# A change to a kernel

A Trainium2 kernel in Tile. Each change is traced through the code before it is run; then its result is given, and at the end why.

## The inputs

From the reference program:

~~~python
D_MODEL = 1024
BATCH = 1
SEQ = 512
DEPTH = 2
HEAD_DIM = 64
A_Q_HEADS = 8
A_KV_HEADS = 2
A_BLOCK = 128
WINDOW = 128
ROPE_THETA = 10000.0
B_HEADS = 8
GRID_W = 64
NA_MAX_KH = 8
NA_KW = 16
NA_QBLOCK_W = 16
NA_SPAN_W = 2 * NA_KW
A_Q_DIM = A_Q_HEADS * HEAD_DIM
A_KV_DIM = A_KV_HEADS * HEAD_DIM
B_DIM = B_HEADS * HEAD_DIM
ATTN_IN = A_Q_DIM + 2 * A_KV_DIM + 3 * B_DIM
ATTN_OUT = A_Q_DIM + B_DIM
SSM_D_INNER = 2 * D_MODEL
SSM_HEAD_DIM = 64
SSM_HEADS = SSM_D_INNER // SSM_HEAD_DIM
SSM_GROUPS = 8
SSM_STATE = 128
SSM_CONV = 5
SSM_CHUNK = 128
SSM_CONV_DIM = SSM_D_INNER + 2 * SSM_GROUPS * SSM_STATE
SSM_IN = SSM_D_INNER + SSM_CONV_DIM + 2 * SSM_HEADS
D_FF = 4 * D_MODEL
DN_ALPHA = (2 * DEPTH) ** 0.25
DN_BETA = (8 * DEPTH) ** -0.25
LN_EPS = 1e-5
RMS_EPS = 1e-5
NEG_INF = -1e30
N_ATTN_LAYERS = (DEPTH + 1) // 2
N_SSM_LAYERS = DEPTH // 2
kernel_name = "hybrid_window_natten_ssd_encoder"
_drawn_inputs = setup_inputs
def setup_inputs(seed: int = 0) -> dict:
    key = jax.random.key(seed)
    ks = jax.random.split(key, 20)
    f32 = jnp.float32
    nrm = lambda k, shp, sc: jax.random.normal(k, shp, f32) * sc
    dt0 = jnp.exp(jax.random.uniform(ks[9], (N_SSM_LAYERS, 2 * SSM_HEADS), f32,
                                     jnp.log(1e-3), jnp.log(1e-1)))
    return {
        "x": nrm(ks[0], (BATCH, SEQ, D_MODEL), 1.0),
        "attn_w_in": nrm(ks[1], (N_ATTN_LAYERS, D_MODEL, ATTN_IN), D_MODEL ** -0.5),
        "attn_sink": nrm(ks[2], (N_ATTN_LAYERS, A_Q_HEADS), 1.0),
        "attn_rpb": nrm(ks[3], (N_ATTN_LAYERS, B_HEADS, 2 * NA_MAX_KH - 1, 2 * NA_KW - 1), 0.1),
        "attn_w_out": nrm(ks[4], (N_ATTN_LAYERS, ATTN_OUT, D_MODEL), ATTN_OUT ** -0.5 * DN_BETA),
        "ssm_w_in": nrm(ks[5], (N_SSM_LAYERS, D_MODEL, SSM_IN), D_MODEL ** -0.5),
        "ssm_conv_w": nrm(ks[6], (N_SSM_LAYERS, SSM_CONV, SSM_CONV_DIM), SSM_CONV ** -0.5),
        "ssm_conv_b": nrm(ks[7], (N_SSM_LAYERS, SSM_CONV_DIM), 0.02),
        "ssm_dt_bias": dt0 + jnp.log(-jnp.expm1(-dt0)),
        "ssm_A_log": jnp.log(jax.random.uniform(ks[10], (N_SSM_LAYERS, 2, SSM_HEADS), f32, 1.0, 16.0)),
        "ssm_D": 1.0 + nrm(ks[11], (N_SSM_LAYERS, SSM_HEADS), 0.05),
        "ssm_norm_w": 1.0 + nrm(ks[12], (N_SSM_LAYERS, SSM_D_INNER), 0.05),
        "ssm_w_out": nrm(ks[13], (N_SSM_LAYERS, SSM_D_INNER, D_MODEL), SSM_D_INNER ** -0.5 * DN_BETA),
        "mlp_w1": nrm(ks[14], (DEPTH, D_MODEL, D_FF), D_MODEL ** -0.5),
        "mlp_w2": nrm(ks[15], (DEPTH, D_FF, D_MODEL), D_FF ** -0.5 * DN_BETA),
        "ln1_g": 1.0 + nrm(ks[16], (DEPTH, D_MODEL), 0.05),
        "ln1_b": nrm(ks[17], (DEPTH, D_MODEL), 0.02),
        "ln2_g": 1.0 + nrm(ks[18], (DEPTH, D_MODEL), 0.05),
        "ln2_b": nrm(ks[19], (DEPTH, D_MODEL), 0.02),
    }
def setup_inputs(seed=0):
    import zlib
    import numpy as np
    out = dict(_drawn_inputs(seed))
    spreads = {}
    factors = {'attn_sink': 8.0,
     'attn_rpb': 8.0,
     'ssm_conv_b': 5.224,
     'ssm_D': 6.158,
     'ssm_norm_w': 3.328}
    for name, (base, spread) in spreads.items():
        noise = np.random.default_rng([zlib.crc32(name.encode()), seed]).standard_normal(out[name].shape)
        drawn = base * np.exp(spread * noise) if base else spread * noise
        out[name] = __import__('jax').numpy.asarray(drawn.astype(out[name].dtype))
    for name, factor in factors.items():
        out[name] = (out[name] * factor).astype(out[name].dtype)
    return out
~~~

## The kernel

This version passes the check below. Parts that the changes do not touch are left out, as marked.

~~~python
from contextlib import ExitStack
import numpy as np
import concourse.bass as bass
import concourse.tile as tile
from concourse import mybir
from concourse._compat import with_exitstack
F32 = mybir.dt.float32
F32R = mybir.dt.float32r
AF = mybir.ActivationFunctionType
ALU = mybir.AluOpType
PSUM = bass.MemoryType.PSUM
DRAM = bass.MemoryType.DRAM
P = 128
T = 512
D = 1024
NT = T // P
KD = D // P
NEG = -1.0e30
ALPHA = 4.0 ** 0.25
LN_EPS = 1e-5
RMS_EPS = 1e-5
QSCALE = 0.125
# ... lines 23 to 29 stand in the diff
_INS = [
    "x", "xT", "w_att", "w_vb", "w_ao", "w_dt", "w_ssm", "w_so", "w_m1", "w_m2",
    "rpb", "sink", "ln", "conv_w", "conv_b", "dt_bias", "a_log", "d_skip", "norm_w",
    "c_ident", "c_cos", "c_sin", "c_amask", "c_nmask", "c_trif", "c_trib", "c_dmask",
]
class Weights:
    def __init__(self, nc, pool, sources, ahead, in_order):
# ... lines 37 to 44 left out
        self.at = 0
    def prepare(self, after=(), between=None):
        if self.at >= len(self.sources):
            return
        nc = self.nc
        src = self.sources[self.at]
        wide = self.wide_from <= self.at < self.wide_until and (self.at - self.wide_from) % (4 + self.extra) < self.extra
        pool = self.pools[1 if wide else 0]
        self.at += 1
        n = src.shape[1]
        raw = pool.tile([P, 1024], F32, name="w_raw")
        if self.lent:
            hi, lo = self.lent.pop(0)
        else:
            hi = pool.tile([P, 1024], F32R, name="w_hi")
            lo = pool.tile([P, 1024], F32R, name="w_lo")
        eng = nc.gpsimd if self.at - 1 in ON_POOL else nc.vector
        for cols in (slice(0, n),) if between is None else (slice(0, n // 2), slice(n // 2, n)):
            nc.sync.dma_start(out=raw[:, cols], in_=src[:, cols])
            split = [nc.scalar.activation(hi[:, cols], raw[:, cols], AF.Copy),
                     eng.tensor_tensor(lo[:, cols], raw[:, cols], hi[:, cols].bitcast(F32), op=ALU.subtract)]
            for ins in split:
                for first in after:
                    if first.ins.engine == ins.ins.engine:
                        self.in_order(ins, first)
            if between is not None:
                between()
        self.ready.append((hi, lo))
    def widen(self, pool, extra, n):
        self.extra = extra
        self.pools = [self.pools[0], pool]
        self.wide_from = self.at + 4 - len(self.ready)
        self.wide_until = self.at - len(self.ready) + n
    def pop(self):
        return self.ready.pop(0) if self.ready else self.next()
    def next(self, after=()):
        while len(self.ready) < self.ahead + 1 and self.at < len(self.sources):
            self.prepare(after)
        return self.ready.pop(0)
class Slots:
    def __init__(self, pool):
        self.pool = pool
    def hi(self, dtype=F32R):
        return self.pool.tile([P, KD, T], dtype, name="hi")
    def lo(self, dtype=F32R):
        return self.pool.tile([P, KD, T], dtype, name="lo")
# ... lines 91 to 93 left out
def tile_encoder_trunk(ctx: ExitStack, tc: tile.TileContext, a: dict, out: bass.AP, stop=None):
    nc = tc.nc
    PE, ACT, DVE, POOL = nc.tensor, nc.scalar, nc.vector, nc.gpsimd
    const = ctx.enter_context(tc.tile_pool(name="const", bufs=1))
    slots_a = Slots(ctx.enter_context(tc.tile_pool(name="slots_a", bufs=1)))
    slots_b = Slots(ctx.enter_context(tc.tile_pool(name="slots_b", bufs=1)))
    w_pool = ctx.enter_context(tc.tile_pool(name="w", bufs=4))
# ... lines 101 to 129 left out
    weights = Weights(nc, w_pool, sources, 3, in_order)
# ... lines 131 to 136 left out
    with tc.tile_pool(name="xload", bufs=KD) as xload:
# ... lines 138 to 142 left out
        ks = iter(range(KD))
        weights.prepare(between=lambda: load_x(next(ks)))
# ... lines 145 to 174 left out
    def split3(ps, lhs_h, lhs_l, rhs_h, rhs_l, first, last):
        PE.matmul(ps, lhs_h, rhs_h, start=first, stop=False)
        PE.matmul(ps, lhs_h, rhs_l, start=False, stop=False)
        PE.matmul(ps, lhs_l, rhs_h, start=False, stop=last)
    def project(ps, chunk, xh, xl, cols=slice(0, T), m=P):
        wh = chunk[0][:, :KD * m].rearrange("p (k m) -> p k m", k=KD)
        wl = chunk[1][:, :KD * m].rearrange("p (k m) -> p k m", k=KD)
        for k in range(KD):
            split3(ps[:m, cols], wh[:, k, :], wl[:, k, :], xh[k][:, cols], xl[k][:, cols],
                   k == 0, k == KD - 1)
    def project_steps(ps, chunk, xh, xl):
        for k in range(KD):
            split3(ps, chunk[0][:, k * P:k * P + P], chunk[1][:, k * P:k * P + P], xh[k], xl[k],
                   k == 0, k == KD - 1)
            yield
    def run(steps):
        for _ in steps:
            pass
    def split_out(src, hi, lo):
        ACT.activation(hi, src, AF.Copy)
        return DVE.tensor_tensor(lo, src, hi.bitcast(F32), op=ALU.subtract)
    def sweep_lead(yh, yl, banks, chunks, n, first=0):
        for c in range(first, first + chunks):
            wh, wl = weights.next()
            for kk in range(2):
                k = 2 * c + kk
                while len(yh) <= k:
                    yield
                for t in range(NT):
                    ts = slice(t * P, t * P + P)
                    split3(banks[t], yh[k][:, ts], yl[k][:, ts],
                           wh[:, kk * 512:kk * 512 + 512], wl[:, kk * 512:kk * 512 + 512],
                           k == 0, k == n - 1)
                    yield
    class Main:
        def __init__(self, stack, li, load_from, x_slots, h_slots):
            self.x_slots, self.h_slots = x_slots, h_slots
            self.res_pool = stack.enter_context(tc.tile_pool(name=f"res{li}", bufs=1))
            self.tmp = stack.enter_context(tc.tile_pool(name=f"lntmp{li}", bufs=2))
            self.lnp = stack.enter_context(tc.tile_pool(name=f"lnp{li}", bufs=1))
            self.bank = banks_of(stack, {"b": 2, "t": 2})
            self.res = [self.res_pool.tile([P, D], F32, name=f"res{t}") for t in range(NT)]
            for t in range(NT):
                nc.sync.dma_start(out=self.res[t], in_=load_from[t * P:(t + 1) * P, :])
        def more_weights(self, bufs, n):
            self.w2_ctx = tc.tile_pool(name="w2", bufs=bufs)
            weights.widen(self.w2_ctx.__enter__(), bufs, n)
        def fewer_weights(self):
            self.w2_ctx.__exit__(None, None, None)
        def load_ln(self, row):
            self.g = self.lnp.tile([P, D], F32, name="ln_g")
# ... lines 226 to 232 stand in the diff
                    between()
                cols = slice(hf * 512, hf * 512 + 512)
                lead = n if hf == 0 else n - 8
                if hf == 0 and begun is not None:
                    banks = begun
                else:
                    banks = [mm_bank() if hf == 0 else self.bank("t" if n > 8 and t < 2 else "b") for t in range(NT)]
                    for _ in sweep_lead(yh, yl, banks, lead // 2, n):
                        pass
                tail = [weights.pop() if c else weights.next() for c in range((n - lead) // 2)]
# ... lines 243 to 252 stand in the diff
                    if tail:
                        ts = slice(t * P, t * P + P)
                        for c, (wh, wl) in enumerate(tail):
                            for kk in range(2):
                                k = lead + 2 * c + kk
                                wc = slice(kk * 512, kk * 512 + 512)
                                split3(banks[t], yh[k][:, ts], yl[k][:, ts], wh[:, wc], wl[:, wc],
                                       k == 0, k == n - 1)
                    self.drain(r, banks[t], scale_res)
                    if finish is not None:
                        if t == 0:
                            self.stats = self.lnp.tile([P, NT, 6], F32, name="stats")
                        DVE.bn_stats(self.stats[:, t, :], r)
                    if tail:
                        weights.prepare()
        def drain(self, r, ps, scale_res):
            if scale_res:
# ... lines 270 to 277 stand in the diff
                pieces = 2 if t == NT - 1 and lead == 0 else 1
                w = 512 // pieces
                stats = self.tmp.tile([P, 1 + pieces, 6], F32, name=f"stats{pieces}")
                for p in range(pieces):
# ... lines 282 to 289 stand in the diff
                            wc = slice(kk * 512 + p * w, kk * 512 + p * w + w)
                            split3(ps, yh[k][:, ts], yl[k][:, ts], wh[:, wc], wl[:, wc],
# ... lines 292 to 304 stand in the diff
            neg = self.tmp.tile([P, 1], F32, name="neg")
            ve = self.tmp.tile([P, 1], F32, name="ve")
            DVE.tensor_scalar(ve, mv[:, 1:2], LN_EPS, None, op0=ALU.add)
            DVE.tensor_scalar(neg, mv[:, 0:1], -1.0, None, op0=ALU.mult)
            rstd = self.tmp.tile([P, 1], F32, name="rstd")
            POOL.tensor_tensor(rstd, ve, half, op=ALU.pow)
            halves = [slice(hf * 512, hf * 512 + 512) for hf in range(2)]
            us = [self.tmp.tile([P, 512], F32, name="ln_u") for _ in halves]
            for u, cols in zip(us, halves):
                DVE.scalar_tensor_tensor(u, self.res[t][:, cols], neg, self.g[:, cols],
# ... lines 315 to 322 stand in the diff
        def transpose(self, t):
            ts = slice(t * P, t * P + P)
            for kk in range(KD // 4):
                ks = slice(kk * 4, kk * 4 + 4)
                ps = self.bank("t")
                for j in range(4):
# ... lines 329 to 338 stand in the diff
                for i in range(n):
# ... lines 340 to 345 stand in the diff
        def mlp(self, layer, ends):
            xh, xl = rows_of(self.xT[0]), rows_of(self.xT[1])
            hh, hl = rows_of(self.h_slots.hi()), rows_of(self.h_slots.lo())
            def act(ps, i):
                r = self.tmp.tile([P, T], F32, name="relu")
                s = self.tmp.tile([P, T], F32, name="sq")
                ACT.activation(r, ps, AF.Relu)
                ACT.activation(hh[i], r, AF.Square)
                DVE.tensor_tensor(s, r, r, op=ALU.mult)
                DVE.tensor_tensor(hl[i], s, hh[i].bitcast(F32), op=ALU.subtract)
            for q in range(4):
# ... lines 357 to 361 left out
                for i in range(first, 8):
                    ps = mm_bank()
                    project(ps, weights.next(), xh, xl)
                    act(ps, i)
                if q == 3:
                    self.load_ln(2 * layer + 1)
                self.sweep(hh, hl, q == 0, **(ends if q == 3 else {}))
        def overlapped(self, then=None):
            def finish(t):
                if t == 0:
# ... lines 372 to 378 stand in the diff
        bank = banks_of(stack, {"o": 1, "s": 2, "t": 1})
        cos = ap.tile([P, T], F32)
        sin = ap.tile([P, T], F32)
        amask = ap.tile([P, 384], F32)
        nmask = ap.tile([P, 3, 32], F32)
# ... lines 384 to 390 left out
        DVE.tensor_scalar(nsink, sink, -1.0, None, op0=ALU.mult)
        def rope(ps):
            sw = wk.tile([P, T], F32, name="sw", bufs=1)
            for q, s in enumerate((1, 0, 3, 2)):
                ACT.activation(sw[32 * q:32 * q + 32, :], ps[32 * s:32 * s + 32, :], AF.Copy)
            r = wk.tile([P, T], F32, name="rot", bufs=1)
            DVE.tensor_tensor(r, ps, cos, op=ALU.mult)
            POOL.tensor_tensor(sw, sw, sin, op=ALU.mult)
            DVE.tensor_tensor(r, r, sw, op=ALU.add)
            return r
        def stack_q(src):
            res = []
            for e in range(2):
# ... lines 404 to 406 left out
                ACT.activation(st[s, :], src[s, :], AF.Copy, scale=QSCALE)
                DVE.scalar_tensor_tensor(st[o, :], src[s, :], QSCALE, st[s, :].bitcast(F32),
                                         op0=ALU.mult, op1=ALU.subtract)
                res.append(st)
            return res
        def stack_k(src, e, kh, kl):
            s = slice(64 * e, 64 * e + 64)
            o = slice(64 - 64 * e, 128 - 64 * e)
            ACT.activation(kh[s, :], src[s, :], AF.Copy)
            ACT.activation(kh[o, :], src[s, :], AF.Copy)
            DVE.tensor_tensor(kl[s, :], src[s, :], kh[s, :].bitcast(F32), op=ALU.subtract)
            DVE.tensor_tensor(kl[o, :], src[s, :], kh[s, :].bitcast(F32), op=ALU.subtract)
            return kh, kl
        def proj(ps):
            return project_steps(ps, weights.next(), xh, xl)
        vb_d = dram.tile([T, 512], F32, name="vb_d")
        banks = [mm_bank() for _ in range(NT)]
        for c in range(4):
            wh, wl = weights.next()
            for kk in range(2):
                k = 2 * c + kk
                for t in range(NT):
                    ts = slice(t * P, t * P + P)
                    split3(banks[t], xh[k][:, ts], xl[k][:, ts],
# ... lines 431 to 489 left out
        class UnitA:
# ... lines 491 to 494 left out
            def scores(self):
# ... lines 496 to 510 left out
                hs = slice(2 * self.pair, 2 * self.pair + 2)
# ... lines 512 to 549 left out
        class UnitB:
            def __init__(self, pair, j, env):
                self.pair, self.j, self.env = pair, j, env
            def scores(self):
# ... lines 554 to 566 left out
                for e in range(2):
                    es = slice(256 * e, 256 * e + 256)
                    DVE.tensor_tensor_reduce(
                        s[:, es], s_ps[:, es], env["bias"][e][NA_TYPE[j]].rearrange("p r c -> p (r c)"),
                        1.0, NEG, ALU.add, ALU.max, rm[:, e:e + 1])
                DVE.tensor_scalar(nm, rm, -1.0, None, op0=ALU.mult)
# ... lines 573 to 577 left out
                POOL.tensor_tensor(s_v, s_v, bc(rc.unsqueeze(2), [P, 2, 256]), op=ALU.mult)
                self.s = s
            def turn(self):
# ... lines 581 to 584 left out
                ACT.activation(self.pt, t_ps, AF.Copy)
                yield
                yield
# ... lines 588 to 602 left out
        envs = [{} for _ in range(8)]
        preparations = [prepare_a(i // 2, envs[i]) if i % 2 == 0 else prepare_b(i // 2, envs[i])
                        for i in range(8)]
        yh, yl = [], []
        oh, ol = [], []
        begun = {}
        def first_sweep():
            begun["banks"] = [mm_bank() for _ in range(NT)]
# ... lines 611 to 627 stand in the diff
            p = i // 4
            if i % 4 == 0 and p < 8:
                if p + 2 < 8:
                    if filler is not None:
                        run(filler)
                    filler = preparations[p + 2]
                elif p == 6:
                    run(filler)
                    filler = first_sweep()
            def fill(slot):
                for _ in range(int(rates[p][4 * (i % 4) + slot])):
                    next(filler, None)
# ... lines 640 to 642 left out
            if 0 <= i - lag < len(units):
                for slot, _ in enumerate(units[i - lag].turn()):
# ... lines 645 to 648 left out
            if 0 <= i - lag - 1 < len(units):
                o_ps = units[i - lag - 1].values()
                if o_ps is not None:
                    if not yh:
                        oh, ol = rows_of(slots_b.hi()), rows_of(slots_b.lo())
                    h1, h2 = oh[len(yh)], ol[len(yh)]
                    split_out(o_ps, h1, h2)
                    yh.append(h1)
                    yl.append(h2)
            fill(3)
        run(filler)
        return yh, yl, begun["banks"]
    def flat(t):
        return t.rearrange("p c h -> p (c h)")
    def step_sizes(main, ps):
        u_h = main.tmp.tile([P, T], F32, name="relu")
        ACT.activation(u_h[:64, :], ps[:64, :], AF.Identity, bias=dtb)
        dps = main.bank("t")
# ... lines 667 to 670 left out
        DVE.scalar_tensor_tensor(e, u, -1.0, u, op0=ALU.mult, op1=ALU.max)
        pin(ACT.activation(e, e, AF.Exp, scale=-1.0))
        DVE.tensor_scalar(w, e, 1.0, None, op0=ALU.add)
        d = main.tmp.tile([P, T], F32, name="sq")[:, :256]
        DVE.scalar_tensor_tensor(d, w, -1.0, e, op0=ALU.add, op1=ALU.subtract)
        DVE.reciprocal(e, w)
        DVE.tensor_tensor(d, d, e, op=ALU.mult)
        pin(ACT.activation(w, w, AF.Ln))
        DVE.tensor_tensor(w, w, d, op=ALU.subtract)
        DVE.scalar_tensor_tensor(w, u, 0.0, w, op0=ALU.max, op1=ALU.add)
        DVE.tensor_scalar(flat(ac_tok), w, 1.0e-37, None, op0=ALU.max)
        pin(ACT.activation(flat(ac_tok), flat(ac_tok), AF.Ln))
        DVE.tensor_tensor(wdec, dt_tok, bc(an.unsqueeze(1), [P, NT, 64]), op=ALU.mult)
# ... lines 684 to 688 left out
    def ssd(stack, main, banks, finish):
        xh, xl = rows_of(main.xT[0]), rows_of(main.xT[1])
        late = stack.enter_context(tc.tile_pool(name="ssdl", bufs=2))
# ... lines 692 to 724 left out
        def conv(ps, i, name, bufs):
            acc = wk.tile([P, T], F32, name=name, bufs=bufs)
            ACT.activation(acc, ps, AF.Identity, bias=cb_[:, i:i + 1], scale=cw[:, i, 2:3])
            for k, lo_o, lo_i, n in ((0, 2, 0, T - 2), (1, 1, 0, T - 1), (3, 0, 1, T - 1), (4, 0, 2, T - 2)):
                DVE.scalar_tensor_tensor(acc[:, lo_o:lo_o + n], ps[:, lo_i:lo_i + n], cw[:, i, k:k + 1],
                                         acc[:, lo_o:lo_o + n], op0=ALU.mult, op1=ALU.add)
            return acc
        full = [P, NT, P]
        y_tiles = []
        tiles = {}
        at = [0]
        tasks = []
        def due():
            while tasks and tasks[0][0] <= at[0]:
                tasks.pop(0)[2]()
        def later(step, fn):
            tasks.append((step, len(tasks) and max(t[1] for t in tasks) + 1, fn))
            tasks.sort(key=lambda t: t[:2])
        def fill_to(n):
            while at[0] < n:
                due()
                next(steps, None)
                at[0] += 1
# ... lines 748 to 750 left out
        def convolved(i, name, bufs, key):
            ps = mm_bank()
            yield from project_steps(ps, weights.next(), xh, xl)
            tiles[key] = conv(ps, i, name, bufs)
        def spare():
            def pairs(name, bufs, n):
                return [wk.tile([P, T], F32R, name=name, bufs=bufs) for _ in range(n)]
            yield pairs("bt", 2, 1) + pairs("ct", 2, 1)
            yield pairs("xs", 4, 2)
            for _ in range(2):
                t = wk.tile([P, 2, T], F32R, name="r", bufs=2)
                yield t[:, 0, :], t[:, 1, :]
            for _ in range(1):
                t = wk.tile([P, 2, T], F32R, name="tb", bufs=2)
                yield t[:, 0, :], t[:, 1, :]
            yield pairs("e", 6, 2)
            yield pairs("z", 2, 2)
            yield [late.tile([P, T], F32R, name="m", bufs=3) for _ in range(2)]
        def gate(g, j, ps):
            z = wk.tile([P, T], F32, name="z", bufs=2)
# ... lines 771 to 778 stand in the diff
                zs = [banks[3]] if g == 0 else []
                for j in range(len(zs), 2):
                    zs.append(mm_bank())
                    yield from project_steps(zs[j], weights.next(), xh, xl)
                for j in range(2):
                    later(base + (0 if g == 0 else 33 if g < G - 1 else 2 + 6 * j), lambda g=g, j=j, ps=zs[j]: gate(g, j, ps))
                if g == 0:
                    for j in range(2):
                        yield from convolved(j, "xs", 4, ("x", 0, j))
                        later(at[0] + 6, lambda j=j: silu(("x", 0, j)))
                    yield from convolved(17, "bt", 2, ("b", 1))
                    yield from convolved(25, "ct", 2, ("c", 1))
                if g + 1 < G:
                    for n in "bc":
                        later(base + (41 if g == 0 else 34), lambda n=n, g=g: silu((n, g + 1)))
# ... lines 794 to 800 stand in the diff
            hf = 4 * g + h
            v = {}
            def loads():
                v["r"] = wk.tile([P, 2, T], F32, name="r", bufs=2)
                for d in range(2):
                    nc.sync.dma_start(out=v["r"][:, d, :],
                                      in_=ac_d[32 * d + hf:32 * d + hf + 1, :].partition_broadcast(P))
            def masks():
                v["x"] = wk.tile([P, 2, NT, P], F32, name="tb", bufs=2)
                POOL.tensor_tensor(v["x"], v["r"].rearrange("p d (c l) -> p d c l", c=NT),
                                   bc(dmask.unsqueeze(2), [P, 2, NT, P]), op=ALU.add)
            def exps(d, c):
                pin(ACT.activation(v["x"][:, d, c, :], v["x"][:, d, c, :], AF.Exp,
                                   bias=ac_tok[:, c, 32 * d + hf:32 * d + hf + 1]))
            def sums():
                es[g, h] = wk.tile([P, NT, P], F32, name="e", bufs=6)
                POOL.tensor_tensor(es[g, h], v["x"][:, 0], v["x"][:, 1], op=ALU.add)
            later(load, loads)
            later(mask, masks)
            for i in range(8):
                later(exp + i // 2, lambda i=i: exps(i // NT, i % NT))
            later(total, sums)
        def decay_rows(g, j, load, exp):
            r2 = []
            def loads():
                r2.append(late.tile([P, 2, 384], F32, name="r2", bufs=3))
                for d in range(2):
                    for q in range(2):
                        row = 32 * d + 4 * g + 2 * j + q
                        c0 = P - P * d
                        nc.sync.dma_start(out=r2[0][64 * q:64 * q + 64, d, :],
                                          in_=ac_d[row:row + 1, c0:c0 + 384].partition_broadcast(64))
            def exps():
                pin(ACT.activation(r2[0], r2[0], AF.Exp))
                rs[g, j] = r2[0]
            later(load, loads)
            later(exp, exps)
        def to_tok(src, name, dve=False):
# ... lines 839 to 844 left out
            else:
                ACT.activation(t.rearrange("p c f -> p (c f)"), ps, AF.Copy)
            return t
        def scaled(g, ys):
# ... lines 849 to 853 left out
            DVE.tensor_tensor(qs[0], qs[0], qs[1], op=ALU.add)
            yield
            sps = bank("aux")
            if g + 1 < G:
# ... lines 858 to 861 left out
                ACT.activation(sums, sps[:, :P], AF.Copy)
                yield
# ... lines 864 to 870 left out
            rstd = late.tile([P, NT], F32, name="rstd", bufs=2)
            DVE.tensor_scalar(rstd, sums, 1.0 / 256.0, RMS_EPS, op0=ALU.mult, op1=ALU.add)
            POOL.tensor_tensor(rstd, rstd, bc(half, [P, NT]), op=ALU.pow)
            row = late.tile([P, T], F32, name="q1", bufs=1)
            yield
            if g + 1 < G:
                tps = bank("aux")
                PE.transpose(tps[:NT, :P], rstd, ident)
                rt = late.tile([P, T], F32, name="q0", bufs=1)[:NT, :P]
                ACT.activation(rt, tps[:NT, :P], AF.Copy)
                nc.sync.dma_start(out=rs_d[g].rearrange("(c l) -> c l", c=NT), in_=rt)
                nc.sync.dma_start(out=row, in_=rs_d[g:g + 1, :].partition_broadcast(P))
                yield
            else:
                wide = late.tile([P, NT, P], F32, name="q0", bufs=1)
                ACT.activation(wide, bc(rstd.unsqueeze(2), full), AF.Copy)
# ... lines 887 to 889 left out
            for j, y in enumerate(ys):
                DVE.scalar_tensor_tensor(y, y, nw[:, 2 * g + j:2 * g + j + 1], row, op0=ALU.mult, op1=ALU.mult)
            y_tiles.extend(ys)
        y_big = slots_b.hi(F32), slots_b.lo(F32)
        steps = stream()
        for i, (col, name) in enumerate(((16, "bt"), (24, "ct"))):
            tiles[name[0], 0] = conv(banks[1 + i], col, name, 2)
        for name in "bc":
            later(3, lambda name=name: silu((name, 0)))
        fill_to(12)
        dt_sums()
        later(30, dt_exps)
        for g in range(G):
            o = 16 + 48 * g
# ... lines 904 to 915 stand in the diff
            n = 4 if g in (1, G - 1) else 0
            for h in range(2):
                p = o + 5 * h + n
                decay_inner(g, 2 + h, o - 7 + 4 * h, p, p + 6, p + 11)
                if g + 1 < G:
                    decay_inner(g + 1, h, p + 7, p + 12, p + 17, p + 22)
            if g + 1 < G:
                decay_rows(g + 1, 0, o + 20, o + 31)
        ys = None
# ... lines 925 to 932 stand in the diff
                m = late.tile([P, NT, P], F32, name="m", bufs=3)
                DVE.tensor_tensor(m, cb, es.pop((g, h)), op=ALU.mult)
                ms.append(m)
            def weighted(j, d):
                t = late.tile([P, 3, 2, 64], F32, name=f"xw{j}{d}", bufs=1)
                hd = 32 * d + 4 * g + 2 * j
                DVE.tensor_tensor(t, x_tok[j][:, d:d + 3, :].rearrange("p c (h e) -> p c h e", h=2),
                                  bc(wdec[:, d:d + 3, hd:hd + 2].unsqueeze(3), [P, 3, 2, 64]), op=ALU.mult)
                xw[j, d] = t
            def from_states(j, d):
# ... lines 943 to 950 left out
                DVE.tensor_tensor(r[:, d, :], ops_[:, :384], r[:, d, :], op=ALU.mult)
            def within(j):
                yps = bank("y")
                for c in range(NT):
                    cs = slice(c * P, c * P + P)
                    for e in range(2):
                        PE.matmul(yps[64 * e:64 * e + 64, cs], x_tok[j][:, c, 64 * e:64 * e + 64],
                                  ms[2 * j + e][:, c, :], start=True, stop=True)
                y = y_big[g // 4][:, 2 * (g % 4) + j, :]
                DVE.scalar_tensor_tensor(y, xs[j], dsk[:, 2 * g + j:2 * g + j + 1], yps,
                                         op0=ALU.mult, op1=ALU.add)
                r = rs.pop((g, j))
                POOL.tensor_tensor(y[:, P:], y[:, P:], r[:, 0, :], op=ALU.add)
                POOL.tensor_tensor(y[:, :384], y[:, :384], r[:, 1, :], op=ALU.add)
                def gated(g=g):
                    DVE.tensor_tensor(y, y, tiles.pop(("z", g, j)), op=ALU.mult)
                later(at[0] + 5, gated)
                return y
            if g > 0:
                norm = scaled(g - 1, ys)
                later(o + 7, lambda norm=norm: next(norm))
            wait()
            bt, ct = tiles.pop(("b", g)), tiles.pop(("c", g))
# ... lines 974 to 979 left out
            wait()
# ... lines 981 to 983 left out
            xw = {}
            ms = []
            for j in range(2):
                wait()
                xs.append(tiles.pop(("x", g, j)))
# ... lines 989 to 998 stand in the diff
                ps = bank("aux")
                for d in range(2):
                    c = s if d == 0 else 3 - s
                    for j in range(2):
                        PE.matmul(ps[:, d * 256 + j * P:d * 256 + j * P + P], b_tok[:, c, :],
# ... lines 1004 to 1007 left out
                if s == 0:
                    ACT.activation(pf, ps, AF.Copy)
                else:
                    POOL.tensor_tensor(pv, prev[-1],
                                       bc(cdec[:, s - 1, :, 4 * g:4 * g + 4].unsqueeze(3), [P, 2, 4, 64]),
                                       op=ALU.mult)
                    DVE.tensor_tensor(pf, pf, ps, op=ALU.add)
# ... lines 1015 to 1024 stand in the diff
            from_states(0, 1)
# ... lines 1026 to 1031 stand in the diff
            from_states(1, 1)
            wait()
            ys.append(within(1))
        norm = scaled(G - 1, ys)
        fill_to(at[0] + 7)
        next(norm)
        fill_to(at[0] + 6)
        next(norm)
        fill_to(at[0] + 5)
        run(norm)
        fill_to(at[0] + 80)
        run(steps)
        return y_tiles
    def out_rows(t):
        return out[t * P:(t + 1) * P, :]
    def store_halves(main, t):
        for hf in range(2):
            cols = slice(hf * 512, hf * 512 + 512)
            nc.sync.dma_start(out=out_rows(t)[:, cols], in_=main.res[t][:, cols])
    def body():
        with ExitStack() as st:
            yh, yl, begun = attention(st)
# ... lines 1054 to 1060 stand in the diff
                main.fewer_weights()
                return
            main.sweep(yh, yl, True, begun=begun, **main.overlapped())
            if stop == "mlp0":
                main.mlp(0, {"finish": lambda t: nc.sync.dma_start(out=out_rows(t), in_=main.res[t])})
                main.fewer_weights()
                return
            main.mlp(0, main.overlapped(
                lambda t: nc.sync.dma_start(out=x2_d[t * P:(t + 1) * P, :], in_=main.res[t])))
            banks = main.first_tiles(4, (64, P, P, P),
                                     lambda i, ps: step_sizes(main, ps[0]) if i == 1 else None)
            main.fewer_weights()
        yh, yl = [], []
        begun = []
        def split_y(y, pool_hi, pool_lo):
            split_out(y, pool_hi, pool_lo)
# ... lines 1077 to 1089 stand in the diff
                ys = ssd(st, main, banks, first_sweep)
        with ExitStack() as st:
            main = Main(st, 1, x2_d, slots_b, slots_a)
            main.load_ln(2)
            main.more_weights(1, 9)
            yp = tc.tile_pool(name="yh", bufs=1)
            ypool = yp.__enter__()
# ... lines 1097 to 1104 stand in the diff
                main.sweep(yh, yl, True, lambda t: nc.sync.dma_start(out=out_rows(t), in_=main.res[t]), begun)
                yp.__exit__(None, None, None)
                main.fewer_weights()
                return
            def lend():
                free = [t.rearrange("p (c k) n -> p c (k n)", k=2) for t in (slots_a.hi(), slots_a.lo())]
                return [(free[0][:, i, :], free[1][:, i, :]) for i in range(4)]
            main.sweep(yh, yl, True, begun=begun, between=split_again, lend=lend, **main.overlapped())
            yp.__exit__(None, None, None)
            main.fewer_weights()
            main.more_weights(4, 64)
            main.mlp(1, {"finish": lambda t: store_halves(main, t)})
            main.fewer_weights()
# ... lines 1118 to 1151 left out
def _layout(v):
# ... lines 1153 to 1157 left out
    cols = [wi[:, 512:640], wi[:, 640:768], wi[:, 0:512]]
# ... lines 1159 to 1168 left out
    cols = [wb[0], wc[0], wz[0], wx[0], wb[1], wc[1], wx[1]]
# ... lines 1170 to 1211 left out
~~~

## The check

Each version is built for the chip and then run in the instruction-level simulator with its race detector on. The run must end, and the outputs must be finite and agree with the reference within bounds. A version can fail by a data race, a semaphore race, a deadlock, NaN or inf, wrong values, a read of memory that it has not written, or a refusal by the build. The simulator fills memory that was never written with NaN and refuses most reads of bytes that still belong to an earlier tile. Tile gives a tile its slot at its first write; tiles of one tag take their slots in the order in which the code first writes them, while other ready work may be reordered; a deadlock over slots is found when the kernel is built.

## Change 1, to the kernel above

~~~diff
--- before.py
+++ after.py
@@ -23,7 +23,7 @@
 ON_POOL = (50, 79, 82, 86, 87, 88, 90, 91, 92, 95, 119, 121, 127, 129, 138, 139, 140, 141, 143, 147, 150, 151, 153, 154, 160, 161, 163, 167, 168, 171, 179)
 G = 8
 E = mybir.EngineType
-SO_ORDER = tuple(range(1, 9)) + (0,) + tuple(range(9, 16))
+SO_ORDER = tuple(range(2, 10)) + (0, 1) + tuple(range(10, 16))
 NA_START = (0, 8, 24, 32)
 NA_TYPE = (0, 1, 1, 2)
 NA_OFF = (16, 8, 0)
@@ -226,7 +226,7 @@
             self.b = self.lnp.tile([P, D], F32, name="ln_b")
             nc.sync.dma_start(out=self.g, in_=a["ln"][2 * row:2 * row + 1, :].partition_broadcast(P))
             nc.sync.dma_start(out=self.b, in_=a["ln"][2 * row + 1:2 * row + 2, :].partition_broadcast(P))
-        def sweep(self, yh, yl, scale_res, finish=None, begun=None, within=None, between=None, lend=None):
+        def sweep(self, yh, yl, scale_res, finish=None, begun=None, ends=False, between=None, lend=None):
             n = len(yh)
             for hf in range(2):
                 if hf == 1 and between is not None:
@@ -243,10 +243,8 @@
                 if hf == 1 and finish is not None:
                     if lend is not None:
                         weights.lent = lend()
-                    for _ in range(4):
-                        weights.prepare()
                     with tc.manual_schedule(engines={E.PE, E.Activation, E.DVE, E.Pool}):
-                        self.last_half(yh, yl, banks, tail, lead, n, scale_res, finish, within)
+                        self.last_half(yh, yl, banks, tail, lead, n, scale_res, finish, ends)
                     continue
                 for t in range(NT):
                     r = self.res[t][:, cols]
@@ -270,8 +268,7 @@
                 self.drained = DVE.scalar_tensor_tensor(r, r, ALPHA, ps, op0=ALU.mult, op1=ALU.add)
             else:
                 DVE.tensor_tensor(r, r, ps, op=ALU.add)
-        def last_half(self, yh, yl, banks, tail, lead, n, scale_res, finish, within):
-            left = iter(())
+        def last_half(self, yh, yl, banks, tail, lead, n, scale_res, finish, ends):
             for t in range(NT):
                 ts = slice(t * P, t * P + P)
                 r = self.res[t][:, 512:]
@@ -282,8 +279,11 @@
                     pc = slice(p * w, p * w + w)
                     ps = (self.bank("b") if p else banks[t])[:, pc]
                     for c, (wh, wl) in enumerate(tail):
-                        if t == NT - 1 and within is not None and c == (0, 2)[pieces == 1] and p == pieces - 1:
-                            within()
+                        if ends and t == 2 and c == 2:
+                            self.transpose(0)
+                        if ends and t == 3 and c == (0, 2)[pieces == 1] and p == pieces - 1:
+                            self.transpose(1)
+                            weights.prepare()
                             run(left)
                         for kk in range(2):
                             k = lead + 2 * c + kk
@@ -292,13 +292,15 @@
                                    k == 0, k == n - 1)
                     self.drain(r[:, pc], ps, scale_res)
                     DVE.bn_stats(stats[:, 1 + p, :], r[:, pc])
-                if t == 2 and within is not None:
-                    self.transpose(0)
+                if t == 3:
+                    weights.prepare()
                 DVE.tensor_copy(stats[:, 0, :], self.stats[:, t, :])
                 left = self.norm(t, stats, finish)
                 next(left)
-                if t != 2 or within is None:
+                if t != 2 or not ends:
                     run(left)
+                if t in (0, 3):
+                    weights.prepare()
         def norm(self, t, stats, finish):
             mv = self.tmp.tile([P, 2], F32, name="mv")
             DVE.bn_aggr(mv, stats)
@@ -315,8 +317,8 @@
                                          op0=ALU.add, op1=ALU.mult)
             yield
             for u, cols in zip(us, halves):
-                self.last = DVE.scalar_tensor_tensor(self.res[t][:, cols], u, rstd, self.b[:, cols],
-                                                     op0=ALU.mult, op1=ALU.add),
+                DVE.scalar_tensor_tensor(self.res[t][:, cols], u, rstd, self.b[:, cols],
+                                         op0=ALU.mult, op1=ALU.add)
             finish(t)
         def new_xT(self):
             self.xT = self.x_slots.hi(), self.x_slots.lo()
@@ -329,10 +331,12 @@
                     k = kk * 4 + j
                     PE.transpose(ps[:, j * P:j * P + P], self.res[t][:, k * P:k * P + P], ident)
                 ps_v = ps.rearrange("p (j t) -> p j t", j=4)
-                split_out(ps_v, self.xT[0][:, ks, ts], self.xT[1][:, ks, ts])
+                hi, lo = self.xT[0][:, ks, ts], self.xT[1][:, ks, ts]
+                self.turned = (ACT.activation(hi, ps_v, AF.Copy),
+                               DVE.tensor_tensor(lo, ps_v, hi.bitcast(F32), op=ALU.subtract))
         def first_tiles(self, n, m=P, then=None):
             xh, xl = rows_of(self.xT[0]), rows_of(self.xT[1])
-            chunks = [weights.next(self.last) for i in range(n)]
+            chunks = [weights.pop() for i in range(n)]
             banks = [mm_bank() for _ in range(n)]
             ms = m if isinstance(m, tuple) else (m,) * n
             for hf in range(2):
@@ -340,6 +344,9 @@
                     project(banks[i], chunks[i], xh, xl, slice(hf * 256, hf * 256 + 256), ms[i])
                     if hf == 0 and i in (1, 2):
                         self.transpose(i + 1)
+                    if hf == 0 and i == 2:
+                        for _ in range(3):
+                            weights.prepare(self.turned)
                     if hf == 1 and then is not None:
                         then(i, banks)
             return banks
@@ -372,7 +379,7 @@
                     self.new_xT()
                 if then is not None:
                     then(t)
-            return {"finish": finish, "within": lambda: self.transpose(1)}
+            return {"finish": finish, "ends": True}
     def attention(stack):
         ap = stack.enter_context(tc.tile_pool(name="att", bufs=1))
         wk = stack.enter_context(tc.tile_pool(name="attw", bufs=2))
@@ -611,17 +618,17 @@
             begun["gen"] = sweep_lead(yh, yl, begun["banks"], 4, 8)
             yield from begun["gen"]
         run(preparations[0])
+        run(preparations[1])
         v_ps = bank("s")
         for c in range(NT):
             PE.transpose(v_ps[:, c * P:c * P + P], vaT[:, c * P:c * P + P], ident)
         ACT.activation(va.rearrange("p c d -> p (c d)"), v_ps, AF.Copy)
-        run(preparations[1])
         units = []
         for i in range(8):
             units += [(UnitA if i % 2 == 0 else UnitB)(i // 2, n, envs[i]) for n in range(4)]
         filler = None
         lag = 2
-        rates = ("0000221020000001", "2002002200202121", "0000112000002011", "1010100024110140",
+        rates = ("2000201010000002", "2002002200202121", "0000112000002011", "1010100024110140",
                  "1010001010010201", "0100411101003103", "2000100014101201", "1202111000000310",
                  "032230112224")
         for i in range(len(units) + lag + 1):
@@ -771,8 +778,11 @@
             pin(ACT.activation(z, ps, AF.Silu))
             tiles["z", g, j] = z
         def stream():
+            sweep = finish(y_tiles, spare())
             for g in range(G):
                 base = 16 + 48 * g
+                if g == G - 1:
+                    later(base, lambda: next(sweep))
                 if 0 < g < G - 1:
                     yield from convolved(16 + g + 1, "bt", 2, ("b", g + 1))
                     yield from convolved(24 + g + 1, "ct", 2, ("c", g + 1))
@@ -794,7 +804,7 @@
                     for j in range(2):
                         yield from convolved(2 * (g + 1) + j, "xs", 4, ("x", g + 1, j))
                         later(base + (38, 46)[j], lambda j=j, g=g: silu(("x", g + 1, j)))
-            yield from finish(y_tiles, spare())
+            yield from sweep
         es = {}
         rs = {}
         def decay_inner(g, h, load, mask, exp, total):
@@ -904,12 +914,12 @@
             if g == 0:
                 for h, at_steps in enumerate(((14, 20, 31, 36), (15, 23, 35, 40), (25, 37, 40, 45), (26, 41, 45, 50))):
                     decay_inner(0, h, *at_steps)
-                decay_rows(0, 0, 30, 47)
-                decay_rows(0, 1, 31, 48)
+                decay_rows(0, 0, 30, 40)
+                decay_rows(0, 1, 31, 44)
                 decay_inner(1, 0, 38, 46, 50, 56)
                 decay_inner(1, 1, 42, 51, 64, 69)
                 decay_rows(1, 0, 55, 69)
-                decay_rows(1, 1, 60, 69)
+                decay_rows(1, 1, 62, 70)
                 continue
             if g > 1:
                 decay_rows(g, 1, o - 6, o + (20 if g == G - 1 else 1))
@@ -925,8 +935,9 @@
         for g in range(G):
             o = 16 + 48 * g
             times = iter([o + n for n in (
-                (0, 5, 8, 16, 28, 29, 30, 32, 35, 36, 39, 41, 42, 44, 46, 48) if g == 0 else
-                (0, 0, 3, 5, 12, 16, 18, 19, 22, 27, 30, 31, 35, 39, 40, 45))])
+                (0, 5, 8, 17, 29, 30, 31, 32, 32, 36, 37, 39, 40, 41, 42, 45) if g == 0 else
+                (0, 0, 3, 5, 15, 16, 19, 21, 25, 27, 28, 31, 32, 34, 35, 38) if g == G - 1 else
+                (0, 0, 4 if g == 1 else 3, 6 if g == 1 else 5, 18, 19, 22, 28, 30, 30, 31, 35, 38, 39, 40, 45))])
             def wait():
                 fill_to(next(times))
             def inner(h):
@@ -989,10 +1000,6 @@
                 x_tok.append(to_tok(xs[j], f"xtok{j}"))
                 for d in range(2):
                     later(max(at[0] + 1, 31), lambda j=j, d=d: weighted(j, d))
-            for _ in range(2):
-                wait()
-                if g > 0:
-                    next(norm)
             prev = []
             for s in range(3):
                 wait()
@@ -1015,10 +1022,10 @@
                 prev.append(pv)
             for h in range(3):
                 later(at[0] + 1 + h, lambda h=h: inner(h))
-            wait()
-            if g > 0:
-                next(norm)
-                later(at[0] + 10, lambda norm=norm: run(norm))
+            for _ in range(2):
+                wait()
+                if g > 0:
+                    next(norm)
             wait()
             from_states(0, 0)
             wait()
@@ -1026,6 +1033,10 @@
             wait()
             ys = [within(0)]
             later(at[0] + 1, lambda: inner(3))
+            wait()
+            if g > 0:
+                next(norm)
+                later(at[0] + 8, lambda norm=norm: run(norm))
             wait()
             from_states(1, 0)
             wait()
@@ -1054,7 +1065,7 @@
         x2_d = dram.tile([T, D], F32, name="x2_d")
         with ExitStack() as st:
             main = Main(st, 0, a["x"], slots_a, slots_b)
-            main.more_weights(4, 68)
+            main.more_weights(4, 72)
             main.load_ln(0)
             if stop == "attn":
                 main.sweep(yh, yl, True, lambda t: nc.sync.dma_start(out=out_rows(t), in_=main.res[t]), begun)
@@ -1077,13 +1088,15 @@
             yh.append(pool_hi)
             yl.append(pool_lo)
         def first_sweep(y_tiles, spare):
+            for i in range(2):
+                split_y(y_tiles[i], *next(spare))
+            yield
             hs, ls = rows_of(slots_a.hi()), rows_of(slots_a.lo())
-            split_y(y_tiles[0], *next(spare))
             begun.extend([mm_bank() for _ in range(NT)])
             for n, _ in enumerate(sweep_lead(yh, yl, begun, 8, 16)):
                 if n % 3 == 0 and len(yh) < min(16, len(y_tiles)):
                     i = len(yh)
-                    split_y(y_tiles[i], *((hs[i - 1], ls[i - 1]) if i < 9 else next(spare)))
+                    split_y(y_tiles[i], *((hs[i - 2], ls[i - 2]) if i < 10 else next(spare)))
                 yield
         with ExitStack() as st:
             with tc.manual_schedule(engines={E.PE, E.Activation, E.DVE, E.Pool}):
@@ -1097,8 +1110,8 @@
             hs = rows_of(ypool.tile([P, KD, T], F32R, name="y_hi"))
             ls = rows_of(ypool.tile([P, KD, T], F32R, name="y_lo"))
             def split_again():
-                yh[:] = yh[1:9] + hs
-                yl[:] = yl[1:9] + ls
+                yh[:] = yh[2:10] + hs
+                yl[:] = yl[2:10] + ls
                 for i, k in enumerate(SO_ORDER[8:]):
                     in_order(split_out(ys[k], hs[i], ls[i]), main.drained)
             if stop == "ssm":
~~~

### Trace

**Step 1. Inventory, in diff order.**
- `SO_ORDER` becomes 2..9, 0, 1, 10..15.
- `sweep`: `within` becomes `ends`, and the four `weights.prepare()` calls before the manual schedule go away.
- `last_half`: `transpose(0)` moves into t=2 at c=2. `transpose(1)`, a prepare and `run(left)` sit inside t=3. Prepares also follow t=0 and t=3, with one before the t=3 norm (tags `w_raw`, `w_hi`, `w_lo`, bank `t`).
- `norm` drops `self.last`, and `transpose` records `self.turned`.
- `first_tiles` pops its chunks and prepares three at i=2.
- `overlapped` returns `ends`.
- Attention: `preparations[1]` moves before `v_ps`, and `rates[0]` changes.
- `stream`: `next(sweep)` becomes a task at step 352.
- `decay_rows` times, the `times` lists and the places of `next(norm)` change.
- `more_weights` goes from 68 to 72.
- `first_sweep` splits two y tiles early, and `split_again` slices 2:10.

**Step 2. Does `SO_ORDER` match the tiles?** `yh[0]` and `yh[1]` come from `spare`. For i = 2..9, `hs[i - 2]` gives rows 0..7 of slots_a. `yh[2:10]` is y2..y9, which is `SO_ORDER[:8]`. `SO_ORDER[8:]` is 0, 1, 10..15, eight entries for `hs[0..7]`. The weight packing that uses the constant is in left-out lines; the printed side agrees with itself.

**Step 3. Does `spare` have enough entries?** It yields bt/ct, xs, r, r, tb, e, z, m, so eight. The new code takes 2 early and 6 for i = 10..15, so eight. No StopIteration arises.

**Step 4. Can the early take deadlock under the manual order?** Stream g=0 uses 8 + 16 + 16 + 16 = 56 steps and each middle group 48, so stream g=7 starts at step 344 and registers the task for 352. The bt and ct spares follow b7 and c7 and take the slots of b6 and c6. The later of their last uses, that of c6 in `from_states(1, 1)` of g=6, is at 304+40 = 344. The xs pair follows x(7,1), whose conv is emitted at 344, and takes the slots of x(6,0) and x(6,1). `within(1)` of g=6 is emitted at 304+45 = 349. Every releasing instruction precedes 352 in program order. y0 and y1 were extended during g=1, so they exist.

**Step 5. Is the generator re-entered, or does it run too late?** The tasks run from `due()`, before `next(steps, None)`, so `sweep` is not executing. z of g=7 takes steps 344..359, and `yield from sweep` begins at 360, after the first `next`. slots_a is first written there, after the last `project_steps` matmul on `xh`. The gates of g=7 are registered at 360 and run at 361. `begun[0]` is written at 360 and `begun[2]` at 362, so the ACT reads of the z banks come earlier even if the mm rotation is four.

**Step 6. Later spares.** One split happens per three steps, with i=10 at 384. The last r mask is at 352+9, and the last tb sum is at 352+20. i=12 has to await `y_tiles` from `run(norm)` at 352+32+8 = 392. z and m come after the last norm. Nothing is taken before its users.

**Step 7. Wait count.** The calls per group are 1+1+2+3+2+1+1+1+1+1+1+1 = 16. Each of the three lists has 16 numbers.

**Step 8. Is anything popped before it exists?**
- g=0: x(0,1) is silu'd at 30 and popped at 33. `weighted` runs at 31 and 34, and the states start at 45. `inner` runs at 48, 49, 50, and es totals are at 36, 40, 45; h=3 is totalled at 50 and used at 56.
- rs(0,0) is exponentiated at 40 and `from_states(0, 0)` is at 52. rs(0,1) is at 44 against 57.
- g=1: es(1,2) is at 79 and `inner(2)` at 89. rs(1,1) is at 70.
- Middle group: es(g,2) is at o+11 and `inner(2)` at o+25.
- g=7: es(7,2) is at o+15 and `inner(2)` at o+22; es(7,3) is at o+20 and `inner(3)` at o+32. rs(7,1) is at o+20 and read at o+34.

r2 has three buffers. The load of (1,1) at 62 reuses (0,0), released by the Pool adds at 55. (g,1) at o-6 reuses (g-1,0), released at previous o+35.

**Step 9. Norm order.** The old and new code both make four `next` calls and then `run`. In a middle group `run` is at o+46 and the next norm starts at o+55. `gated` of j=1 runs at o+50, so y is complete by then. For g=7, `run` is at o+40, `gated` of j=1 at o+43, and `scaled(7)` starts at o+45. The q0 and q1 single buffers are not requested out of order. Printed `bank("aux")` uses are drained before the generator yields; lines 858 to 861 and 864 to 870 are left out.

**Step 10. Weight counts in `last_half`.** `next` fills to four and pops; three pops leave `ready` at 0. Prepares come after t=0, inside t=3, before the norm and after t=3, four in all. `first_tiles` pops exactly four. In the t=3 condition, two pieces give p=1, c=0 and one piece gives p=0, c=2; each fires once.

**Step 11. Do those prepares want slots of the live tail?** Let c0 be the next chunk at `more_weights(4, 72)`. Wide chunks are c0+4..7, then every other four. Tail c0..3 is narrow and the prepares are wide. The mlp uses 64 chunks, so its last tail is c0+64..67. (64-4)%8 = 4 makes that narrow, and 68..71 are wide, in slots of 60..63. `first_tiles` reads them before `fewer_weights`. c0+72..74 are narrow, after the tail. With the old 68 the next four would have shared the tail's pool; 72 fits the move.

In the second Main, chunks 8..11 use the four lent pairs. Only `w_raw` comes from the pool, and its readers are the earlier splits. The lent slots_a tiles need the sweep over `yh[2:10]` done, which is issued before `last_half`.

**Step 12. Transposes inside the sweep.** `transpose(0)` at t=2 needs res[0], fully normed at t=0. `transpose(1)` needs res[1], normed at t=1. With n=16, banks[0] and banks[1] are the two `t` slots, both drained before t=2, c=2. `left` of t=2 runs before `norm(3)` takes `ln_u`. The new xT lands in slots_a or slots_b, whose old contents have had their last read issued: the projections, or the `split_again` reads of `ys`.

**Step 13. `prepare(self.turned)`.** At i=2 it holds `transpose(3)`'s ACT and DVE instructions, both with `.ins`. The argument order matches `in_order(split_out(...), main.drained)`, later instruction first. A Pool subtract matches neither engine. No cycle results, since transpose 3 does not need those chunks.

**Step 14. Attention.** v_ps needs vaT, whose writer is left out. `preparations[0]` still precedes it, and moving `preparations[1]` ahead only delays v_ps. `rates[0]` sums to 8 before and after, and `run(filler)` finishes any rest. Whether `prepare_b` reads `va` is not printed.

**Step 15. Weighing.** No fault was met. The riskiest new access is the early split into bt, ct and xs slots at step 352; `within(1)` at 349 and `from_states(1, 1)` at 344 close it. The second is the prepares under the manual schedule, closed by 72 and the eight-chunk alternation. What remains is hidden: `_layout`'s use of `SO_ORDER`, `prepare_b`, and the aux bank count. The forecast is a pass.

Verdict before the run: it passes the check (chance of passing: 87 in 100).

### Result

The version passed the check.

## Why change 1 passed

A near version deadlocked:

~~~text
DeadlockException: Deadlock detected!
Tile w_hi_4936 (needed by I-4939, InstActivation from kernel.py::64) is waiting for a slot of tag 'w_hi' (without tag= or offset=, a tile's tag is its name) of pool 'w' (bufs=4); all of that tag's slots are held by w_hi_4780, w_hi_4810, w_hi_4840, w_hi_4883.
Tile w_raw_5248 (needed by I-5251, InstDMACopy from kernel.py::63) is waiting for a slot of tag 'w_raw' (without tag= or offset=, a tile's tag is its name) of pool 'w' (bufs=4); all of that tag's slots are held by w_raw_4935, w_raw_5080, w_raw_5115, w_raw_5137.
If the tiles on a line above must be live at the same time, raise bufs= for their tag or give some of them another tag.
[cut]
~~~

From that version to this one:

~~~diff
--- before.py
+++ after.py
@@ -1066,5 +1066,5 @@
         with ExitStack() as st:
             main = Main(st, 0, a["x"], slots_a, slots_b)
-            main.more_weights(4, 68)
+            main.more_weights(4, 72)
             main.load_ln(0)
             if stop == "attn":
~~~

The place most likely to break is the weight prefetch that moved inside `with tc.manual_schedule(...)`. The first mlp's last sweep has n = 8, so `tail` is c0+64..67. Since (64-4)%8 = 4, these chunks are narrow and fill all four slots of pool `w`. `last_half` prepares c0+68 after t = 0, yet the tail's last reads come in t = 3, piece 1. `more_weights(4, 72)` sets `wide_until` to c0+72, so 68..71 go to pool `w2`, where 60..63 have already been read.

With 68 they are narrow. The message fits: `w_hi_4936`, needed by I-4939, waits on four held slots, likely the tail's. `w_raw_5248` waits behind four raws, likely those of 68..71.

The cycle is likely this: the blocked Copy sits ahead of `transpose(0)`'s evacuation in ACT's fixed order. `transpose(1)` then cannot get a "t" bank (two slots), and PE never reaches the reads that free the tail.

The older kernel passed with 68, likely because its four prepares stood before the manual block, so their splits could be scheduled later. The rule, that a slot is freed only after its tile's last use and a fixed order cannot pass a blocked instruction, fits the message and the one-line repair; that `tc.manual_schedule` fixes the order is inferred, since its code is not printed. No chip run is shown.

The trace in hindsight. The forecast was right. Step 11 decided it: it placed the tail and 68..71 in different pools and saw that "the old 68" would share one. It stopped short of the cycle through `transpose(1)`. Step 15 ranked this second, behind the early split; the near run shows that a one-number error here is fatal. Steps 2, 5, 9 and 14 lean on left-out lines (`_layout`, the mm rotation, the norm's hidden part, `prepare_b`). The pass settles those doubts for the simulator only.

To carry over. When a prefetch moves into a fixed-order block, compute for each prefetched chunk which pool it takes, and check that the slot's last reader comes earlier in that order; recount range limits such as `wide_until`.
